# A change to a kernel

A Trainium2 kernel in raw Bass. Each change is traced through the code before it is run; then its result is given, and at the end why.

## The inputs

From the reference program:

~~~python
D_MODEL = 1024
BATCH = 1
SEQ = 512
DEPTH = 1
GRID_W = 64
CTX_LEN = 256
MIX_WIDTH = D_MODEL
HG_WIDTH = MIX_WIDTH // 2
HG_HEADS = 4
HG_KDIM = 128
HG_KEYS = HG_HEADS * HG_KDIM
HG_VDIM = HG_WIDTH // HG_HEADS
SC_WIDTH = MIX_WIDTH - HG_WIDTH
CONV_W = 3
CHUNK = 32
N_EXPERTS = 16
EC_CAPACITY = 2
EXPERT_DFF = 2 * D_MODEL
N_MOD = 6
EPS = 1e-6
IN_COLS = 3 * HG_KEYS + 2 * HG_WIDTH + 3 * SC_WIDTH
PLE_DIM = 256
NSA_HEADS = 8
NSA_GROUPS = 2
NSA_HPG = NSA_HEADS // NSA_GROUPS
HEAD_DIM = 64
CMP_LEN = 32
CMP_STRIDE = 16
CMP_HIDDEN = 256
SEL_LEN = 64
SEL_TOP = 16
WINDOW = 512
Q_BLOCK = 128
FORCE_SCORE = 1e4
CONV_CH = 512
CONV_WIDTH = 31
D_FF = 2816
FFN_CONV_WIDTH = 3
NEG = -1e30
NSA_Q = NSA_HEADS * HEAD_DIM
NSA_KV = 3 * 2 * NSA_GROUPS * HEAD_DIM
NSA_GATE = 3 * NSA_HEADS
CONV_IN = 2 * CONV_CH
MERGE = 2 * D_MODEL
N_IN = NSA_Q + NSA_KV + NSA_GATE + CONV_IN + MERGE
_drawn_inputs = setup_inputs
def setup_inputs(seed=0):
    out = dict(first_inputs(seed))
    for name, value in second_inputs(seed + 1).items():
        if name != "x":
            out[name + "_2"] = value
    return out
def setup_inputs(seed=0):
    import zlib
    import numpy as np
    out = dict(_drawn_inputs(seed))
    spreads = {}
    factors = {'ctx': 7.592,
     'c_ctx': 8.0,
     'norm_mix': 4.583,
     'norm_ffn': 7.118,
     'hg_norm': 8.0,
     'g_mix_2': 2.791,
     'cmp_pos_k_2': 24.063,
     'cmp_pos_v_2': 22.939,
     'conv_b_2': 4.027,
     'conv_ln_g_2': 2.899,
     'conv_ln_b_2': 8.0,
     'b_conv_out_2': 4.956,
     'ffn_conv_b_2': 4.112,
     'g_ple_2': 27.463}
    for name, (base, spread) in spreads.items():
        noise = np.random.default_rng([zlib.crc32(name.encode()), seed]).standard_normal(out[name].shape)
        drawn = base * np.exp(spread * noise) if base else spread * noise
        out[name] = jnp.asarray(drawn.astype(out[name].dtype))
    for name, factor in factors.items():
        out[name] = (out[name] * factor).astype(out[name].dtype)
    return out
~~~

## The kernel

This version passes the check below. Parts that the changes do not touch are left out, as marked.

~~~python
from contextlib import ExitStack
import concourse.bass as bass
from concourse import mybir
F32 = mybir.dt.float32
F32R = mybir.dt.float32r
I32 = mybir.dt.int32
ALU = mybir.AluOpType
ACT = mybir.ActivationFunctionType
AX = mybir.AxisListType
P = 128
T = 512
D = 1024
# ... lines 13 to 17 left out
SEMS = (
    "hi", "lo_v", "pe_gla",
    "pe_pre", "pe_ada", "pe_proj", "pe_scores", "pe_scan", "pe_inter", "pe_fill", "pe_mix", "pe_route", "pe_gather",
    "pe_up", "pe_down", "pe_comb", "pe_sq", "pe_z", "pe_cmp", "pe_att", "pe_val", "pe_mrg", "pe_ffn", "pe_ple", "pe_fin",
# ... lines 22 to 24 left out
    "a_fin1", "v_fin1", "v_norm", "u2h", "u2l_v", "a_z", "v_z", "taps", "a_cmp", "v_cmp", "a_att", "v_att", "g_att",
# ... lines 26 to 33 left out
def build_program(nc, I, out):
    ctx = ExitStack()
    with ctx:
# ... lines 37 to 43 left out
        def val(name, *key):
            return at.get((name, *key) if key else name, 1) if counting else at[(name, *key) if key else name]
# ... lines 46 to 53 left out
        low, high = lay("low", 0, M, F32), lay("high", M, NW - M, F32)
# ... lines 55 to 346 left out
        def sync(sp):
# ... lines 348 to 387 left out
                        sp.wait_ge(s["pe_proj"], val("pe_proj", "cgate", 1, 1))
                    sp.dma_start(ada_in[i], I["w_ada"][0][128 * k:128 * k + 128, 2048 + 1024 * q:3072 + 1024 * q]
                                 ).then_inc(s[f"g{i}"], 16)
            ada_pieces(0, 12)
            for c in range(2, N1 - 1):
                sp.wait_ge(s[freed(c - 2)[0]], val(*freed(c - 2)))
                load_chunk(c)
                if c < 5:
                    ada_pieces(*((12, 16), (16, 26), (26, 32))[c - 2])
            sp.wait_ge(s[freed(N1 - 3)[0]], val(*freed(N1 - 3)))
            load_chunk(N1 - 1)
            sp.wait_ge(s["pe_inter"], val("pe_inter", 1, 3))
            sp.wait_ge(s["a_fill"], val("a_fill"))
            sp.wait_ge(s["v_fill"], val("v_fill"))
            sp.wait_ge(s["g_y"], val("g_y"))
            for i in range(2):
                sp.dma_start(xres[:, 2 * i:2 * i + 2, :], x_v[:, 2 * i:2 * i + 2, :]).then_inc(s[f"x{i}"], 16)
            for n in range(NBLK):
                p, r = divmod(n, 24)
                e = 2 * p + r % 2
                if r < 16:
                    k = r % 8 // 2
                    src = I["w_up" if r > 7 else "w_gate"][0, e][256 * k:256 * k + 256, :]
                    src = src.rearrange("(p r) n -> p (r n)", p=P)
                else:
                    k = (r - 16) // 2
                    src = I["w_down"][0, e][512 * k:512 * k + 512, :].rearrange("(p r) n -> p (r n)", p=P)
                if n == 2:
                    sp.wait_ge(s["v_mix"], val("v_mix", "on", 3))
                    sp.wait_ge(s["pe_mix"], val("pe_mix", "xr", 3, 1))
                    sp.dma_start(once_x, src).then_inc(s["mx"], 16)
                    continue
                if n == 7:
                    sp.dma_start(once_y, src[:, 0:3072]).then_inc(s["my"], 16)
                    sp.dma_start(once_z, src[:, 3072:4096]).then_inc(s["my"], 16)
                    continue
                m = NTH[n]
                i = m % NSLOT
                if m >= NSLOT:
                    used = moe_used(RING[m - NSLOT])
                    sp.wait_ge(s[used[0]], val(*used))
                elif n == 3:
                    sp.wait_ge(s["pe_mix"], val("pe_mix", "res", 3))
                elif n == 5:
                    sp.wait_ge(s["pe_mix"], val("pe_mix", "res", 7))
                if n < NBLK - 4:
                    sp.dma_start(moe_slot[i], src).then_inc(s[f"m{i}"], 16)
                    continue
                sp.dma_start(moe_slot[i][:, 0:2048], src[:, 0:2048]).then_inc(s[f"m{i}"], 16)
                if r % 2:
                    for name, c0, c1 in (("mg", 2048, 4096),) if k == 2 else (("mh", 2048, 3072), ("mq", 3072, 4096)):
                        for e_ in range(2):
                            src = I["w_down"][0, 14 + e_][512 * k:512 * k + 512, :].rearrange("(p r) n -> p (r n)", p=P)
                            sp.dma_start(moe_slot[NTH[n - 1 + e_] % NSLOT][:, c0:c1], src[:, c0:c1]).then_inc(s[f"{name}{e_}"], 16)
            for c in range(N1, NC_):
                if c < N1 + 2:
                    sp.wait_ge(s["pe_down"], val("pe_down", 7, 1 + c - N1))
# ... lines 445 to 451 stand in the diff
            o_v = out[0].rearrange("(t p) d -> p t d", p=P)
            for t in (0, 2, 1, 3):
                name = "v_fin" if t > 1 else "a_fin"
                sp.wait_ge(s[name], val(name, "o", t))
                sp.dma_start(o_v[:, t, :], OUTT[:, t, :]).then_inc(s["out"], 16)
            sp.wait_ge(s["out"], 64)
        def moe_used(n):
            p, r = divmod(n // 2, 12)
            return ("pe_down", p, r - 8) if r >= 8 else ("pe_up", p, r // 4, r % 4)
        def freed(c):
            fixed = {ZF: ("pe_proj", "cgate", 0, 1), VI: ("pe_proj", "vctx", 1), ZB: ("pe_proj", "sigb", 3),
                     QC: ("pe_proj", "q", 3), GC: ("pe_proj", "gtok", 3), GATEC: ("pe_fill", "c", 3),
                     VC_: ("pe_fill", "v", 3), GATEB: ("pe_fill", "b", 3), WO: ("pe_mix", "res", 3),
                     WO + 1: ("pe_mix", "res", 7), CG: ("pe_z", "cg"), CV: ("pe_z", "ci", 3), KV: ("pe_z", "ct", 0),
                     KVG: ("pe_z", "ct", 2), Q2: ("pe_z", "q2", 3), CK1: ("pe_cmp", "rows"), CK1 + 1: ("pe_cmp", "rows"),
                     WO2: ("pe_mrg", "ya", 7), GA1: ("pe_mrg", "ga", 3), GA1 + 1: ("pe_mrg", "ga", 7),
                     CO2: ("pe_mrg", "yb", 7), GB1: ("pe_mrg", "gb", 3), GB1 + 1: ("pe_mrg", "gb", 7),
                     WO3: ("pe_mrg", "wo", 3), WO3 + 1: ("pe_mrg", "wo", 7), PLE: ("pe_ple", "e", 7),
                     PG: ("pe_ple", "pg", 3), PG + 1: ("pe_ple", "pg", 7)}
            if c in fixed:
                return fixed[c]
            if c < DN:
                return ("pe_ffn", "fv", 2 * (c - UP) + 1)
            h, i = divmod(c - DN, 3)
            return ("pe_ffn", "dn", h, KD[i][0] + KD[i][1] - 1)
        def tensor(pe):
            turn = {"order": list(range(8)), "i": 0}
            free, ready = {}, set()
            def after(b):
                if b in free:
                    pe.wait_ge(s[free[b][0]], val(*free[b]))
            def take(key, *reader):
                b = turn["order"][turn["i"] % len(turn["order"])]
                turn["i"] += 1
                after(b)
                free[b], bank_of[key] = reader, b
                return banks[b]
            def claim(b, key, *reader):
                after(b)
                free[b], bank_of[key] = reader, b
                return banks[b]
            def hold(key, *reader):
                o = take(key, *reader)
                i_ = turn["i"] % len(turn["order"])
                turn["order"] = [x_ for x_ in turn["order"][i_:] + turn["order"][:i_] if x_ != bank_of[key]]
                turn["i"] = 0
                return o
            def let_go(key):
                i_ = turn["i"] % len(turn["order"])
                turn["order"] = turn["order"][i_:] + turn["order"][:i_] + [bank_of[key]]
                turn["i"] = 0
            def weights(c, k, nk):
                q = ((k + 1) * 4 - 1) // nk
                for i in (q - 1, q):
                    if i >= 0 and (c, i) not in ready:
                        ready.add((c, i))
                        pe.wait_ge(s["lo_v"], val("lo_v", c, i))
# ... lines 509 to 520 left out
            def project(o, c, j, xh, xl, nk=8, m=128, ks=None):
                wh, wl = tiles(c, nk)
                z = slice(128 * j, 128 * j + m)
                for k in ks or range(nk):
                    weights(c, k, nk)
                    ins = three(o, wh[:, k, z], wl[:, k, z], xh[:, k, :], xl[:, k, :], k == 0, k == nk - 1)
                return ins
            def project_tokens(o, c, t, xh, xl):
                wh, wl = tiles(c, 8)
                z = slice(128 * t, 128 * t + 128)
                for k in range(8):
                    weights(c, k, 8)
# ... lines 533 to 570 left out
            def ctx_gate(c, d):
                wh, wl = tiles(c, 8)
                for h2 in range(2):
                    o = take(("cg", d, h2), "a_proj", "cg", d, h2)
                    pe.wait_ge(s["v_proj"], val("v_proj", "hc"))
                    for hh in range(2):
                        z = slice(256 * h2 + 128 * hh, 256 * h2 + 128 * hh + 128)
                        for k in range(8):
                            weights(c, k, 8)
# ... lines 580 to 597 left out
            for k in range(8):
# ... lines 599 to 604 left out
                weights(ZF, k, 8)
# ... lines 606 to 660 left out
            def gla(d):
# ... lines 662 to 666 left out
                def scored(t):
                    o = take(("sc", d, t), "v_gla", "sc", d, t)
                    z = slice(128 * t, 128 * t + 128)
                    for h in range(4):
                        ins = pe.matmul(o[:, 128 * h:128 * h + 128], gE[:, h, z], gD[:, h, z], start=True, stop=True)
                    up(ins, "pe_scores", d, t)
                scored(0)
                for t in range(4):
                    if t < 3:
                        scored(t + 1)
# ... lines 677 to 724 left out
            def wout(c, os_, js, ks, first, last_, *ready_key):
                wh, wl = tiles(c, 8)
                for k in ks:
                    weights(c, k, 8)
# ... lines 729 to 923 left out
            def four(c, os_, gen, xh, xl, between=()):
                wh, wl = tiles(c, 8)
                for k in range(8):
                    weights(c, k, 8)
# ... lines 928 to 942 left out
            for k in range(8):
                weights(CG, k, 8)
# ... lines 945 to 966 left out
            def columns(c, c0, m, i):
                o = take(("ct", i), "a_z", "ct", i)
                wh, wl = tiles(c, 8)
                for k in range(8):
                    weights(c, k, 8)
# ... lines 972 to 979 left out
            def scores(un, n):
                i, br = un // 2, un % 2
                ts_ = ([0, 1], [2], [3])[n]
                os_ = [take(("s", un, g, n), "v_att", "s", un, g, ts_[-1]) for g in range(2)]
# ... lines 984 to 989 left out
                up(ins, "pe_att", "s", un, n)
# ... lines 991 to 1038 left out
            def compressed():
                pe.wait_ge(s["v_cmp"], val("v_cmp", "kc"))
                for b in range(2):
                    o = take(("pc", 1), "v_att", "pc", 3) if b else claim(1, ("pc", 0), "v_att", "pc", 1)
                    for t in (2 * b, 2 * b + 1):
                        for i in range(4):
                            o4 = o[:, 256 * (t % 2):256 * (t % 2) + 256].rearrange("p (g i c) -> p g i c", g=2, i=4)
                            ins = pe.matmul(o4[:, :, i, :], q2[:, i, 128 * t:128 * t + 128], KC, start=True, stop=True)
                    up(ins, "pe_att", "pc", b)
            def compressed_turned():
                for g in range(2):
                    name = "v_att" if g else "a_att"
                    o = take(("pcT", g), name, "pcT", g)
                    pe.wait_ge(s["v_att"], val("v_att", "pcn"))
                    up(turn_blocks(o, [pcs[:, t, 128 * g:128 * g + 128] for t in range(4)]), "pe_att", "pcT", g)
            def turned(un, g):
                Pb = scored_at(un)
                pe.wait_ge(s["g_att"], val("g_att", un, g, 3))
                for n, kts in enumerate(([0], [1], [2, 3])):
                    reader = "turned_v" if n == 1 else "turned_a"
                    o = take(("pT", un, g, n), reader, un, g, n)
                    blocks = [(kt, t) for kt in kts for t in range(kt, 4)]
                    up(turn_blocks(o, [Pb[:, 1280 * g + off[t] + 128 * kt:1280 * g + off[t] + 128 * kt + 128]
                                       for kt, t in blocks]), "pe_att", "pT", un, g, n)
            def compressed_values(i):
                pe.wait_ge(s["v_att"], val("v_att", "pcT", 1))
                pe.wait_ge(s["a_att"], val("a_att", "pcT", 0))
                pe.wait_ge(s["v_cmp"], val("v_cmp", "vc"))
                for g in range(2):
                    ins = pe.matmul(banks[i % 2][64 * g:64 * g + 64, :], VC[32 * i:32 * i + 32, g, :],
                                    pcT[32 * i:32 * i + 32, g, :], start=False, stop=False, skip_group_check=True)
                if i == 0:
                    up(ins, "pe_cmp", "values")
            def values(un):
                i, br = un // 2, un % 2
                Tb, ob = PTr[un % 2], (un // 2) % 2
                if br == 0:
                    after(ob)
                    free[ob] = ("ol", i)
                elif i:
                    compressed_values(i)
                for kt in range(4):
                    n = min(kt, 2)
                    reader = "turned_v" if n == 1 else "turned_a"
                    for g in range(2):
                        pe.wait_ge(s[reader], val(reader, un, g, n))
                        ins = pe.matmul(banks[ob][64 * g:64 * g + 64, 128 * kt:512], VS[:, br, kt, 64 * g:64 * g + 64],
                                        Tb[:, 1280 * g + offk[kt]:1280 * g + offk[kt] + 512 - 128 * kt],
                                        start=br == 0 and kt == 0, stop=False, skip_group_check=True)
                up(ins, "pe_val", un)
            hidden_rows()
            for un in range(8):
                turned(un, 0)
                if un == 0:
                    hidden_turned()
                    pe.wait_ge(s["a_z"], val("a_z", "q2", 3))
                if un == 1:
# ... lines 1096 to 1113 stand in the diff
            for d in range(8):
                wh, wl = tiles(WO2, 4)
                o = take(("ya", d), "a_mrg", "ya", d)
                z = slice(128 * d, 128 * d + 128)
                for i in range(4):
                    weights(WO2, i, 4)
                    pe.wait_ge(s["ol"], val("ol", i))
                    ins = three(o[:, :], wh[:, i, z], wl[:, i, z], OH[:, i, :], OL[:, i, :], i == 0, i == 3)
                up(ins, "pe_mrg", "ya", d)
            for d in range(8):
                c, j = GA1 + d // 4, d % 4
                o = take(("ga", d), "a_mrg", "ga", d)
                if d == 0:
                    for k in range(8):
                        u2_ready(2, k)
                up(project(o[:, :], c, j, U2H, U2L), "pe_mrg", "ga", d)
            for d in range(8):
                o = take(("gb", d), "a_mrg", "gb", d)
                up(project(o[:, :], GB1 + d // 4, d % 4, U2H, U2L), "pe_mrg", "gb", d)
                if d == 2:
                    o = take(("mu",), "v_mrg", "xc", 3)
                    pe.wait_ge(s["v_mrg"], val("v_mrg", "mean", 3))
                    up(pe.matmul(o[:, :], onesC, csq[:, 0, :], start=True, stop=True), "pe_mrg", "mu")
                if d == 4:
                    o = take(("var",), "a_mrg", "var")
                    pe.wait_ge(s["v_mrg"], val("v_mrg", "vs", 3))
                    up(pe.matmul(o[:, :], onesC, csq[:, 0, :], start=True, stop=True), "pe_mrg", "var")
            for d in range(8):
                wh, wl = tiles(CO2, 4)
                o = take(("yb", d), "v_mrg", "gy", d)
                z = slice(128 * d, 128 * d + 128)
                pe.wait_ge(s["v_mrg"], val("v_mrg", "cl"))
                for i in range(4):
                    weights(CO2, i, 4)
                    ins = three(o[:, :], wh[:, i, z], wl[:, i, z], CH[:, i, :], CL[:, i, :], i == 0, i == 3)
                up(ins, "pe_mrg", "yb", d)
            up(four(WO3, [take(("wo", d), "xt", "wo", d) for d in range(4)], 0, U2H, U2L), "pe_mrg", "wo", 3)
            for j in range(4):
                o = take(("wo", 4 + j), "xt", "wo", 4 + j)
                up(project(o[:, :], WO3 + 1, j, U2H, U2L), "pe_mrg", "wo", 4 + j)
            os_ = [take(("fg" if j < 2 else "fv", j % 2), "v_ffn", "sfg" if j < 2 else "sfv", j % 2) for j in range(4)]
            up(four(UP, os_, 3, V2H, V2L, ((square_sum, 3, "a_ffn", "ln"),)), "pe_ffn", "fv", 1)
            for c in range(1, 11):
                for j in range(2):
                    t = 2 * c + j
                    for n, part in enumerate(("fg", "fv")):
                        o = take((part, t), "v_ffn", "s" + part, t)
                        up(project(o[:, :], UP + c, 2 * n + j, V2H, V2L), "pe_ffn", part, t)
            for h in range(2):
                os_ = [take(("dn", 4 * h + j), "xt", "dn", 4 * h + j) for j in range(4)]
                for i, (k0, nk) in enumerate(KD):
                    c = DN + 3 * h + i
                    wh, wl = tiles(c, nk)
                    for k in range(nk):
                        kk = k0 + k
                        n = 22 * h + kk
                        xh, xl = gh[n % 4]
                        weights(c, k, nk)
# ... lines 1172 to 1219 left out
        def scalar(a):
# ... lines 1221 to 1460 left out
            for w_ in range(2):
                a.wait_ge(s["v_z"], val("v_z", "kcr", w_))
                for g in range(2):
                    for l2 in range(2):
                        ins = copy(kcat[w_][64 * l2:64 * l2 + 64, g, 0:512 - l2], ct[w_][64 * g:64 * g + 64, l2:512])
                up(ins, "a_z", "kcat", w_)
            def plain(i, m):
                a.wait_ge(s["pe_z"], val("pe_z", "ct", i))
                if i < 2:
                    a.wait_ge(s["a_z"], val("a_z", "kcat", i))
                up(copy(ct[i][0:m, :], bank("ct", i)[0:m, :]), "a_z", "ct", i)
            a_divide(a, KVG)
            plain(0, 128)
            a_divide(a, Q2)
            plain(1, 128)
            plain(2, 24)
            def queries(i):
                a.wait_ge(s["pe_z"], val("pe_z", "q2", i))
                up(a.activation(q2[:, i, :], bank("q2", i)[:, :], ACT.Copy, scale=0.125), "a_z", "q2", i)
            def exps(un, g):
                Pb, nm, su = scored_at(un), st[un % 4][:, 0:8], st[un % 4][:, 8:16]
                a.wait_ge(s["v_att"], val("v_att", "nm", un))
                for t in range(4):
                    o = Pb[:, 1280 * g + off[t]:1280 * g + off[t] + 128 * (t + 1)]
                    j = 4 * g + t
                    up(a.activation(o, o, ACT.Exp, bias=nm[:, j:j + 1], scale=rt[:, t:t + 1], accum_out=su[:, j:j + 1]),
                       "a_att", "s", un, g, t)
            def turned(un, g):
                for n, kt, m in ((0, 0, 4), (2, 2, 3)):
                    a.wait_ge(s["pe_att"], val("pe_att", "pT", un, g, n))
                    if un > 1:
                        a.wait_ge(s["pe_val"], val("pe_val", un - 2))
                    o = PTr[un % 2][:, 1280 * g + offk[kt]:1280 * g + offk[kt] + 128 * m]
                    up(copy(o, bank("pT", un, g, n)[:, 0:128 * m]), "turned_a", un, g, n)
            def high_output(i):
                a.wait_ge(s["pe_val"], val("pe_val", 2 * i + 1))
                if i == 0:
                    a.wait_ge(s["pe_cmp"], val("pe_cmp", "values"))
                up(copy(OH[:, i, :], banks[i % 2][:, :]), "oh", i)
            queries(0)
            a.wait_ge(s["v_z"], val("v_z", "tk", 2))
            up(a.activation(flat(GT), flat(GT), ACT.Sigmoid), "a_z", "gt")
            queries(1)
            exps(0, 0)
            queries(2)
            exps(0, 1)
            exps(1, 0)
            queries(3)
            exps(1, 1)
            exps(2, 0)
            a.wait_ge(s["pe_cmp"], val("pe_cmp", "rows"))
            up(a.activation(hrow, bank("cm")[:, 0:256], ACT.Gelu_apprx_tanh), "a_cmp", "rows")
            for un in range(8):
                turned(un, 0)
                if un == 0:
                    a.wait_ge(s["pe_cmp"], val("pe_cmp", "hid"))
# ... lines 1517 to 1535 stand in the diff
            for d in range(8):
                a.wait_ge(s["pe_mrg"], val("pe_mrg", "ya", d))
                up(copy(YAo[:, d, :], bank("ya", d)[:, :]), "a_mrg", "ya", d)
                if d == 1:
                    a_divide(a, GA1)
            for d in range(8):
                a.wait_ge(s["pe_mrg"], val("pe_mrg", "ga", d))
                if d > 1:
                    a.wait_ge(s["v_mrg"], val("v_mrg", "ga", d - 2))
                up(a.activation(ytmp[d % 2], bank("ga", d)[:, :], ACT.Sigmoid), "a_mrg", "ga", d)
                if d in (1, 5):
                    a_divide(a, GA1 + 1 if d == 1 else GB1)
            for d in range(8):
                a.wait_ge(s["pe_mrg"], val("pe_mrg", "gb", d))
                up(a.activation(YB[d], bank("gb", d)[:, :], ACT.Sigmoid), "a_mrg", "gb", d)
                if d == 1:
                    a_divide(a, GB1 + 1)
                if d == 3:
                    for j in range(4):
                        a.wait_ge(s["v_mrg"], val("v_mrg", "xc", j))
                        up(a.activation(csq[:, j, :], CO[:, j, :], ACT.Square), "a_mrg", "csq", j)
                if d == 4:
                    a.wait_ge(s["pe_mrg"], val("pe_mrg", "var"))
                    up(a.activation(rs2, bank("var")[:, :], ACT.Ln, bias=epst), "a_mrg", "var")
                    a.wait_ge(s["a_mrg"], val("a_mrg", "var"))
                    up(a.activation(rs2, rs2, ACT.Exp, scale=-0.5), "a_mrg", "rs2")
                    a_divide(a, CO2)
                    for j in range(4):
                        a.wait_ge(s["v_mrg"], val("v_mrg", "xn", j))
                        up(a.activation(CO[:, j, :], CO[:, j, :], ACT.Silu, scale=col["ln_g"][:, j:j + 1],
                                        bias=col["ln_b"][:, j:j + 1]), "a_mrg", "co", j)
                    a.wait_ge(s["a_mrg"], val("a_mrg", "co", 3))
                    up(copy(CH, CO), "a_mrg", "ch")
            for d in range(8):
                a.wait_ge(s["v_mrg"], val("v_mrg", "gm", d))
                up(copy(U2H[:, d, :], YAo[:, d, :]), "a_mrg", "m", d)
                if d < 4:
                    a_divide(a, WO3, [d])
            a_divide(a, WO3 + 1)
            def gained(gen, d, gain, name):
                a.wait_ge(s["xt"], val("xt", name, d))
                up(a.activation(V2H[:, d, :], XT[:, d, :], ACT.Copy, scale=gain[:, d:d + 1]), "u2h", gen, d)
            for d in range(8):
                gained(3, d, col["g_ffn"], "wo")
                square(3, d, ("wo", d))
                if d == 3:
                    a_divide(a, UP)
            a_divide(a, UP + 1)
            inverse_root(rstd3, 3, "a_ffn")
            def centre_tap(part, o, t, n):
                a.wait_ge(s["v_ffn"], val("v_ffn", "s" + part, t))
                if t > 1:
                    a.wait_ge(s["v_ffn"], val("v_ffn", "gf", t - 2))
                up(a.activation(o, scaled_up[part], ACT.Identity, scale=col["fcw2"][:, n:n + 1],
                                bias=col["fcb"][:, n:n + 1]), "a_ffn", part, t)
            def hidden_high(n):
# ... lines 1592 to 1654 left out
        def vector(v):
            def bank(*key):
                return banks[bank_of[key]] if key in bank_of else banks[0]
            def own_wait(name):
                v.wait_ge(s[name], max(1, so_far(name)))
# ... lines 1660 to 2091 left out
            def conv_taps(n):
                for _ in range(n):
                    j, s_ = divmod(tap[0], 31)
                    tap[0] += 1
                    if s_ == 0:
                        ins = v.tensor_scalar(CO[:, j, :], CI[:, j, :], cw2[:, 120 + j:121 + j], col["conv_b"][:, j:j + 1],
                                              ALU.mult, ALU.add)
                    else:
                        k = 4 * (30 - s_) + j
                        v.wait_ge(s["taps"], val("taps", j, s_ - 1))
                        ins = v.scalar_tensor_tensor(out=CO[:, j, s_:], in0=CI[:, j, :T - s_], scalar=cw2[:, k:k + 1],
                                                     in1=CO[:, j, s_:], op0=ALU.mult, op1=ALU.add)
                    up(ins, "taps", j, s_)
# ... lines 2105 to 2108 left out
            for j in range(4):
# ... lines 2110 to 2112 left out
                own_wait("v_z")
                up(v.tensor_tensor(CI[:, j, :], CI[:, j, :], CO[:, j, :], ALU.mult), "v_z", "cm", j)
                own_wait("v_z")
                if j:
                    conv_taps(3)
                if j == 1:
                    v_divide(v, KV)
            def to_tokens(i, o, m):
                v.wait_ge(s["pe_z"], val("pe_z", "tk", i))
                up(v.tensor_tensor(o, v3(bank("tk", i)[:, 0:4 * m], 4), rt.unsqueeze(2).to_broadcast([P, 4, m]), ALU.mult),
                   "v_z", "tk", i)
            def scaled(o, key, m=P):
                v.wait_ge(s["pe_z"], val("pe_z", *key))
                return v.tensor_tensor(o, bank(*key)[0:m, :], rr[0:m, :], ALU.mult)
            def key_rows(br):
                v.wait_ge(s["pe_z"], val("pe_z", "kz", br))
                up(v.tensor_tensor(KR[:, br, :], bank("kz", br)[:, :], rr, ALU.mult), "v_z", "kz", br)
            up(scaled(ct[0], ("kcat", 0)), "v_z", "kcr", 0)
            conv_taps(4)
            up(scaled(ct[1], ("kcat", 1)), "v_z", "kcr", 1)
            conv_taps(5)
            key_rows(0)
            v_divide(v, KVG)
            v.wait_ge(s["a_z"], val("a_z", "kcat", 1))
            v.wait_ge(s["v_z"], val("v_z", "pad"))
            for w_, pos in enumerate((col["pos_k"], col["pos_v"])):
                for m in range(16):
                    ins = v.tensor_scalar(RB[w_][:, m, :, 0:31], kcat[w_][:, :, 2 * m:2 * m + 481:16], pos[:, m:m + 1], None,
                                          ALU.add)
                up(ins, "v_z", "rb", w_)
            conv_taps(3)
            key_rows(1)
            to_tokens(0, VS[:, 0, :, :], 128)
            conv_taps(6)
            v_divide(v, Q2)
            conv_taps(4)
            to_tokens(1, VS[:, 1, :, :], 128)
            to_tokens(2, GT, 24)
            conv_taps(8)
            def scored(un, n):
                Pb, nm = scored_at(un), st[un % 4][:, 0:8]
                v.wait_ge(s["pe_att"], val("pe_att", "s", un, n))
                if un > 3 and n == 0:
                    v.wait_ge(s["pe_att"], val("pe_att", "pT", un - 4, 1, 2))
                for g in range(2):
                    for t in ([0, 1], [2], [3])[n]:
                        N, c0, j = 128 * (t + 1), 128 * (t == 1), 4 * g + t
                        o = Pb[:, 1280 * g + off[t]:1280 * g + off[t] + N]
                        up(v.tensor_tensor_reduce(o, bank("s", un, g, n)[:, c0:c0 + N], causal[:, 512 - N:512], 1.0, -3e38,
                                                  ALU.add, ALU.max, nm[:, j:j + 1]), "v_att", "s", un, g, t)
            def shifts(un):
                nm = v3(st[un % 4][:, 0:8], 2)
                own_wait("v_att")
                up(v.tensor_tensor(nm, nm, nrt.unsqueeze(1).to_broadcast([P, 2, 4]), ALU.mult), "v_att", "nm", un)
            def weights(un, g):
                su, ri = st[un % 4][:, 8:16], st[un % 4][:, 16:24]
# ... lines 2169 to 2182 stand in the diff
                own_wait("v_att")
                up(v.tensor_tensor(pj, pj, mx.unsqueeze(2).to_broadcast([P, 32, 32]), ALU.subtract), "v_att", "pcs")
            def compressed_weights():
                v.wait_ge(s["a_att"], val("a_att", "pc"))
                up(v.tensor_reduce(sm, pj, AX.X, ALU.add), "v_att", "psm")
                own_wait("v_att")
                up(v.tensor_scalar(sm, sm, 1e-30, None, ALU.max), "v_att", "psg")
                own_wait("v_att")
                up(v.reciprocal(sm, sm), "v_att", "psr")
                own_wait("v_att")
                v.wait_ge(s["a_z"], val("a_z", "gt"))
                up(v.tensor_tensor(v3(sm, 4), v3(sm, 4), GT[:, :, 0:8], ALU.mult), "v_att", "pst")
                own_wait("v_att")
                up(v.tensor_tensor(pj, pj, sm.unsqueeze(2).to_broadcast([P, 32, 32]), ALU.mult), "v_att", "pcn")
            def turned(un, g):
                v.wait_ge(s["pe_att"], val("pe_att", "pT", un, g, 1))
                if un > 1:
                    v.wait_ge(s["pe_val"], val("pe_val", un - 2))
                o = PTr[un % 2][:, 1280 * g + offk[1]:1280 * g + offk[1] + 384]
                up(v.tensor_copy(o, bank("pT", un, g, 1)[:, 0:384]), "turned_v", un, g, 1)
            def low_output(i):
                v.wait_ge(s["oh"], val("oh", i))
                up(v.tensor_tensor(OL[:, i, :], banks[i % 2][:, :], OH[:, i, :].bitcast(F32), ALU.subtract), "ol", i)
            for un in range(3):
# ... lines 2207 to 2225 stand in the diff
                if un == 0:
                    v.wait_ge(s["pe_cmp"], val("pe_cmp", "o"))
                    for g in range(2):
                        ins = v.tensor_copy(KC[64 * g:64 * g + 64, g, :], bank("cmo")[64 * g:64 * g + 64, 0:32])
                    up(ins, "v_cmp", "kc")
# ... lines 2231 to 2256 stand in the diff
                normed(2, d, gain12, rr)
                if d:
                    normed_rest(2, d - 1)
            normed_rest(2, 7)
            conv_taps(3)
            v_divide(v, GA1)
            conv_taps(13)
            for d in range(8):
                v.wait_ge(s["a_mrg"], val("a_mrg", "ga", d))
                up(v.tensor_tensor(YAo[:, d, :], YAo[:, d, :], ytmp[d % 2], ALU.mult), "v_mrg", "ga", d)
                if d in (1, 5):
                    v_divide(v, GA1 + 1 if d == 1 else GB1)
                conv_taps(3 if d < 7 else 2)
            conv_taps(124 - tap[0])
            v.wait_ge(s["taps"], val("taps", 3, 30))
            for j in range(1, 4):
                up(v.tensor_tensor(csq[:, 0, :], CO[:, 0, :] if j == 1 else csq[:, 0, :], CO[:, j, :], ALU.add), "v_mrg", "mean", j)
                own_wait("v_mrg")
            v_divide(v, GB1 + 1)
            v.wait_ge(s["pe_mrg"], val("pe_mrg", "mu"))
            for j in range(4):
                up(v.tensor_tensor(CO[:, j, :], CO[:, j, :], bank("mu")[:, :], ALU.subtract), "v_mrg", "xc", j)
            for j in range(1, 4):
                v.wait_ge(s["a_mrg"], val("a_mrg", "csq", j))
                if j > 1:
                    own_wait("v_mrg")
                up(v.tensor_tensor(csq[:, 0, :], csq[:, 0, :], csq[:, j, :], ALU.add), "v_mrg", "vs", j)
            v.wait_ge(s["a_fin1"], val("a_fin1", "r1"))
            for d in range(8):
                up(v.scalar_tensor_tensor(out=XT[:, d, :], in0=XT[:, d, :], scalar=col["norm_final"][:, d:d + 1], in1=r1,
                                          op0=ALU.mult, op1=ALU.mult), "v_z", "x2", d)
            v.wait_ge(s["a_mrg"], val("a_mrg", "rs2"))
            for j in range(4):
                up(v.tensor_tensor(CO[:, j, :], CO[:, j, :], rs2, ALU.mult), "v_mrg", "xn", j)
            v_divide(v, CO2)
            v.wait_ge(s["a_mrg"], val("a_mrg", "ch"))
            up(v.tensor_tensor(CL, CO, CH.bitcast(F32), ALU.subtract), "v_mrg", "cl")
            def merged_rest(d):
                v.wait_ge(s["a_mrg"], val("a_mrg", "m", d))
                up(v.tensor_tensor(U2L[:, d, :], YAo[:, d, :], U2H[:, d, :].bitcast(F32), ALU.subtract), "v_mrg", "ml", d)
            for d in range(8):
                v.wait_ge(s["pe_mrg"], val("pe_mrg", "yb", d))
                up(v.scalar_tensor_tensor(out=YB[d], in0=bank("yb", d)[:, :], scalar=col["b_co"][:, d:d + 1], in1=YB[d],
                                          op0=ALU.add, op1=ALU.mult), "v_mrg", "gy", d)
                own_wait("v_mrg")
                up(v.tensor_tensor(YAo[:, d, :], YAo[:, d, :], YB[d], ALU.add), "v_mrg", "gm", d)
                if d:
                    merged_rest(d - 1)
                if d in (1, 2, 3, 4):
                    v_divide(v, WO3, [d - 1])
            merged_rest(7)
            v_divide(v, WO3 + 1)
            def gained(gen, d, gain):
                v.wait_ge(s["u2h"], val("u2h", gen, d))
                up(v.scalar_tensor_tensor(out=V2L[:, d, :], in0=XT[:, d, :], scalar=gain[:, d:d + 1],
                                          in1=V2H[:, d, :].bitcast(F32), op0=ALU.mult, op1=ALU.subtract), "u2l_v", gen, d)
# ... lines 2313 to 2428 left out
        def gpsimd(g):
# ... lines 2430 to 2469 left out
            def weights(un, g_):
                Pb, ri = scored_at(un), st[un % 4][:, 16:24]
                i, br = un // 2, un % 2
                g.wait_ge(s["v_att"], val("v_att", "ri", un, g_))
                if un == 0:
                    g.wait_ge(s["a_z"], val("a_z", "gt"))
                for t in range(4):
                    o = Pb[:, 1280 * g_ + off[t]:1280 * g_ + off[t] + 128 * (t + 1)]
                    j, gi = 4 * g_ + t, 8 * (1 + br) + 4 * g_ + i
                    up(g.tensor_scalar(o, o, ri[:, j:j + 1], GT[:, t, gi:gi + 1], ALU.mult, ALU.mult), "g_att", un, g_, t)
            for un in range(8):
                weights(un, 0)
                weights(un, 1)
# ... lines 2483 to 2514 left out
~~~

## The check

Each version is built for the chip and then run in the instruction-level simulator with its race detector on. The run must end, and the outputs must be finite and agree with the reference within bounds. A version can fail by a data race, a semaphore race, a deadlock, NaN or inf, wrong values, a read of memory that it has not written, or a refusal by the build. The simulator fills memory that was never written with NaN and refuses most reads of bytes that still belong to an earlier tile.

## Change 1, to the kernel above

~~~diff
--- before.py
+++ after.py
@@ -445,7 +445,7 @@
                 elif c != CK1 + 1:
                     sp.wait_ge(s[freed(c - 2)[0]], val(*freed(c - 2)))
                 if c == GA1:
-                    sp.wait_ge(s["pe_val"], val("pe_val", 6))
+                    sp.wait_ge(s["pe_att"], val("pe_att", "pT", 7, 1, 2))
                 load_chunk(c)
                 if c == UP:
                     sp.dma_start(ptok, I["p_2"][0, 0].rearrange("(t p) d -> p t d", p=P)).then_inc(s["ptok"], 16)
@@ -1096,18 +1096,17 @@
                     compressed()
                 if un < 5:
                     scores(un + 3, 0)
+                if un:
+                    values(un - 1)
+                if un == 4:
+                    compressed_values(0)
                 turned(un, 1)
                 if un == 0:
                     second_layer()
-                if un == 2:
+                if un == 3:
                     compressed_turned()
                 if un < 5:
                     scores(un + 3, 1)
-                if un:
-                    values(un - 1)
-                if un == 3:
-                    compressed_values(0)
-                if un < 5:
                     scores(un + 3, 2)
             values(7)
             turn["order"], turn["i"] = list(range(8)), 0
@@ -1517,19 +1516,19 @@
                     up(copy(HID.rearrange("p h w g n -> p (h w g n)"), bank("cmT")[:, 0:256]), "a_cmp", "hid")
                 elif un < 6:
                     exps(un + 2, 0)
-                if un == 1:
+                if un == 2:
                     a.wait_ge(s["v_att"], val("v_att", "pcs"))
                     up(a.activation(flat(pcs), flat(pcs), ACT.Exp), "a_att", "pc")
                 turned(un, 1)
-                if un == 2:
+                if un == 3:
                     a.wait_ge(s["pe_att"], val("pe_att", "pcT", 0))
                     up(copy(pcT[:, 0, :], bank("pcT", 0)[:, :]), "a_att", "pcT", 0)
                 if un < 6:
                     exps(un + 2, 1)
                 if un in (2, 3, 4, 5):
                     a_divide(a, WO2, [un - 2])
-                if un in (3, 4, 6):
-                    high_output(un // 2 - 1)
+                if un in (4, 5, 6):
+                    high_output(un - 4)
             high_output(3)
             for d in range(8):
                 normed(2, d)
@@ -2169,14 +2168,15 @@
                 v.wait_ge(s["a_att"], val("a_att", "s", un, g, 3))
                 up(v.reciprocal(ri[:, 4 * g:4 * g + 4], su[:, 4 * g:4 * g + 4]), "v_att", "ri", un, g)
             pj = pcs.rearrange("p t (j c) -> p (t j) c", j=8)
-            def compressed():
+            def compressed_logits():
                 for t in range(4):
                     v.wait_ge(s["pe_att"], val("pe_att", "pc", t // 2))
                     b = bank("pc", t // 2)[:, 256 * (t % 2):256 * (t % 2) + 256]
                     up(v.scalar_tensor_tensor(out=v3(pcs[:, t, :], 8), in0=v3(b, 8), scalar=rt[:, t:t + 1],
                                               in1=cmask[:, t, :].unsqueeze(1).to_broadcast([P, 8, 32]),
                                               op0=ALU.mult, op1=ALU.add), "v_att", "pc", t)
-                own_wait("v_att")
+            def compressed():
+                v.wait_ge(s["v_att"], val("v_att", "pc", 3))
                 up(v.tensor_reduce(mx, pj, AX.X, ALU.max), "v_att", "pcm")
                 own_wait("v_att")
                 up(v.tensor_scalar(mx, mx, NEG / 10, None, ALU.max), "v_att", "pcg")
@@ -2207,19 +2207,20 @@
                 for n in range(3):
                     scored(un, n)
                 shifts(un)
+                if un:
+                    weights(un - 1, 0)
+                    weights(un - 1, 1)
                 if un < 2:
                     conv_taps(4)
-                    weights(un, 0)
-                    weights(un, 1)
             conv_taps(2)
             for un in range(8):
                 turned(un, 0)
+                if un == 1:
+                    compressed_logits()
+                if un < 5:
+                    scored(un + 3, 0)
                 if un > 1:
                     conv_taps(1)
-                if un < 5:
-                    scored(un + 3, 0)
-                if un == 1:
-                    compressed()
                 if un < 6:
                     weights(un + 2, 0)
                 turned(un, 1)
@@ -2231,26 +2232,25 @@
                     for i in range(4):
                         ins = v.tensor_copy(flat(VC[32 * i:32 * i + 32, :, :]), bank("cmo")[0:32, 128:256])
                     up(ins, "v_cmp", "vc")
-                if un > 1:
-                    conv_taps(1)
                 if un < 5:
                     scored(un + 3, 1)
+                    scored(un + 3, 2)
+                    shifts(un + 3)
                 if un == 1:
+                    compressed()
+                if un == 2:
                     compressed_weights()
-                if un == 2:
+                if un == 3:
                     v.wait_ge(s["pe_att"], val("pe_att", "pcT", 1))
                     up(v.tensor_copy(pcT[:, 1, :], bank("pcT", 1)[:, :]), "v_att", "pcT", 1)
-                if un < 5:
-                    scored(un + 3, 2)
-                    shifts(un + 3)
                 if un < 6:
                     weights(un + 2, 1)
-                if un in (3, 4, 6):
-                    low_output(un // 2 - 1)
+                if un in (4, 5, 6):
+                    low_output(un - 4)
                 if un > 3:
                     v_divide(v, WO2, [un - 4])
                 if un > 1:
-                    conv_taps(2 if un < 4 else 1 if un < 5 else 3)
+                    conv_taps(2 if un < 5 else 4)
             low_output(3)
             v.wait_ge(s["pe_val"], val("pe_val", 7))
             for d in range(8):
~~~

### Trace

1. The diff in order.
- Sync queue: the wait before chunk GA1 moves from `pe_val` 6 to `pe_att` ("pT", 7, 1, 2).
- Tensor: `values(un - 1)` moves ahead of `turned(un, 1)`; `compressed_values(0)` goes from un 3 to un 4, `compressed_turned` from un 2 to un 3. Banks 0, 1 and the ring.
- Scalar: Exp of `pcs` at un 2, copy of `pcT[:, 0]` at un 3, `high_output(0..2)` at un 4, 5, 6.
- Vector: `compressed` split into logits and the rest; prologue `weights` one unit later; `scored`, `shifts`, `pcT`, `low_output` and tap counts reordered.

2. GA1 load. Can it overwrite bytes that `values(6)` still reads? On the tensor queue at un 7 the order is now `turned(7,0)`, `values(6)`, `turned(7,1)`. The skill's TensorE page says matmuls complete in program order, so the increment of ("pT", 7, 1, 2) follows `values(6)` and all the transposes of unit 7. The old wait covered the same two sets in the opposite order. Neither wait covers `values(7)`. Closed.

3. Output banks. Bank 0 receives `values(0)` (start), `values(1)`, then `compressed_values(0)` at un 4. At un 4 `values(3)` runs first and writes bank 1 only, including `compressed_values(1)`. The next start in bank 0 is `values(4)` at un 5, after `after(0)` with `free[0] = ("ol", 0)`. The bits of bank 0 stay set in between, so `start=False` accumulates.

4. Is the drain of bank 0 ordered? `high_output(0)` waits `pe_val` 1 and `pe_cmp` "values", issued at tensor un 4. `low_output(0)` waits `oh` 0. Tensor un 5 then waits `ol` 0. Scalar reaches it at un 4 after `turned(4,1)` and `exps(6,1)`; vector reaches it after `scored(7,2)`, `shifts(7)` and `weights(6,1)`. Each needs only tensor work of un 4 or earlier, so no cycle.

5. Bank 1: `claim(1, ("pc",0), ...)` has reader `v_att` ("pc", 1), met in `compressed_logits` at vector un 1. `values(2)` at tensor un 3 waits for it. `values(3)` completes at un 4; `high_output(1)` and `low_output(1)` at un 5; `values(6)` waits `ol` 1 at tensor un 7. `high_output(2)` at un 6 waits `pe_val` 5, issued at tensor un 6 before `turned(6,1)`. The last, i = 3, follows `values(7)`.

6. `PTr` reuse: `turned(un)` on both copy engines waits `pe_val` un-2, which the tensor queue issues during un-1. For un 2 that is `values(0)` at tensor un 1, whose inputs are `turned_a` and `turned_v` of unit 0. Both come in iteration 0.

7. Compressed chain. Tensor un 1: `compressed()` before `scores(4,0)`. Vector un 1: logits before `scored(4,0)`, the same order. `compressed` starts with a wait on `v_att` ("pc", 3), replacing the removed own wait, so the reduce sees all four logit writes. Vector un 1 then raises "pcs" before `weights(3,1)`, whose `exps(3,1)` is in scalar un 1 and no longer behind the "pcs" wait. Scalar un 2 waits "pcs" after `exps(4,0)` and raises "pc"; vector un 2 waits it in `compressed_weights` after `shifts(5)`. Tensor un 3 waits "pcn". All point backwards.

8. Does the ring deadlock at un 3? Tensor takes pcT 0 and pcT 1, then `scores(6,1)` and `scores(6,2)`, four banks. Vector now runs `scored(6,1)` and `scored(6,2)` before it copies pcT 1. A collision would need one of those four takes to reuse the pcT 1 bank. With banks 0 and 1 kept out, the ring has six banks and reuse is at distance six; even a ring of five leaves the four takes clear. The ring setup is in omitted lines. The pcT 0 bank is read by scalar directly after `turned(3,1)`, which waits on none of the later scores.

9. The other ring reuses, at distance six: pcT 0 takes over `turned_a(3,0,2)` and pcT 1 takes over `scores(6,0)` g 0; `scores(6,1)` takes over `scores(6,0)` g 1 and `turned_a(3,1,0)`, and `scores(6,2)` takes over `turned_v(3,1,1)` and `turned_a(3,1,2)`. All their readers precede the dependent waits on their own queues. Correction for completeness at un 1: pc 1 is a ring take, read by logits before vector touches `scored(4,0)`; the next five takes find readers from `turned(1,0)` or earlier.

10. Statistics slots. `scored(un+3)` writes `nm` of slot (un-1)%4; its last readers `exps(un-1)` were waited on by `weights(un-1,1)`. At un 3, unit 6 uses slot 2, last held by unit 2, finished in iteration 0. `ri` of unit un+2 replaces that of un-2: vector has already passed `turned(un,0)`, which depends on `g_att` of unit un and so on gpsimd past un-2. Score storage keeps its wait on ("pT", un-4, 1, 2).

11. Prologue. `scored(0)`, `shifts(0)`; then `scored(1)`, `shifts(1)`, `weights(0,*)`; then unit 2 and `weights(1,*)`. Unit 2 is weighted in loop iteration 0 as before. Scalar `exps(2,0)` needs `nm` 2, raised before `weights(1,*)`; `exps(1,*)` needs `nm` 1. The tensor-side prologue is omitted, but its visible score banks wait on vector's `scored`, which only comes earlier relative to `weights`.

12. Taps. Loop before: 4+4+3+5+5+5 = 26; after: 3+3+3+5+5+5 = 24. `conv_taps(124 - tap[0])` takes up the two, and the mean waits `taps` (3, 30). Each tap waits its predecessor, so values are unchanged.

13. `pcT[:, 0]` and `pcT[:, 1]` are written at un 3; their first reader, `compressed_values(1)` inside `values(3)` at tensor un 4, waits both. `VC` comes from vector un 0 and is waited on.

14. Weighing: the riskiest place is the pcT 1 copy behind `scored(6,2)`, closed by only four takes lying between. The next is the moved GA1 wait, closed by in-order matmul completion. No fault is found; the forecast is a pass, with residual doubt over the omitted ring setup.

Verdict before the run: it passes the check (chance of passing: 88 in 100).

### Result

The version passed the check. It also gave the right result on a Trainium2 chip.

## Why change 1 passed

A near version failed with a data race:

~~~text
RaceCondition: Single-core race (core 0)
WRITE(f_0_4096) without proper synchronization with prior op READ(low) which is PE instruction #4669, but this WRITE is only synchronized with PE instructions through #4668. The current op is SDMA packets on HWDGE queue of SP (qSPDynamicHW) engines 0,1,2,3,4,5,6,7,8,9,10,11,12,13,14,15 (#298 on engine 0).
Prior Instruction I-11574 :  PE Matmult wait:S[s_turned_a]>=27 out=[dt.float32@bank4_set:[[512, 128], [1, 128]]] in=[dt.float32@low_set+16384:[[24832, 128], [1, 128]], dt.float32@low_set+1280:[[24832, 128], [1, 128]]] start_tensor_calc=True stop_tensor_calc=True is_transpose=True tile_size=(128, 128) tile_position=(0, 0) 
[cut]
~~~

From that version to this one:

~~~diff
--- before.py
+++ after.py
@@ -446,5 +446,5 @@
                     sp.wait_ge(s[freed(c - 2)[0]], val(*freed(c - 2)))
                 if c == GA1:
-                    sp.wait_ge(s["pe_val"], val("pe_val", 6))
+                    sp.wait_ge(s["pe_att"], val("pe_att", "pT", 7, 1, 2))
                 load_chunk(c)
                 if c == UP:
~~~

The place most likely to break is the load of chunk GA1. The tensor queue in iteration 7 now runs `turned(7, 0)`, `values(6)`, `turned(7, 1)`, because `values(un - 1)` stands before `turned(un, 1)`. The transposes of `turned(7, 1)` read unit 7's probabilities, and the load overwrites bytes of that memory.

The line that keeps it right is `sp.wait_ge(s["pe_att"], val("pe_att", "pT", 7, 1, 2))`. That increment is attached to the last transpose of unit 7. The skill's TensorE page states that matmuls complete in program order, so it also covers `values(6)` and every earlier transpose.

The near version kept `val("pe_val", 6)`. Its message shows a DMA WRITE(`f_0_4096`) on the SP queue against a READ(`low`) by PE #4669, with `is_transpose=True`, synchronized only through #4668. #4668 is likely the last matmul of `values(6)` and #4669 the first transpose of `turned(7, 1)`. Its wait, `turned_a` >= 27, fits: each unit adds four, so 27 is (6, 1, 0), whose bank is taken again six takes later. In the kernel before the change `values(6)` came after `turned(7, 1)`, so `pe_val` 6 covered those reads. The deciding rule, that a load must be ordered after every earlier read of its bytes by a compute engine, comes from the code and the message.

The trace in hindsight. Step 2 decided it: it ordered `turned(7,0)`, `values(6)`, `turned(7,1)` and showed that the new wait covers both reader sets. Recounted: 26 taps before and 24 after; four ring takes after pcT 1; reuse at distance six. Steps 8 and 9 rested on the left-out ring setup, and step 11 on the left-out tensor prologue. The near message's `turned_a` >= 27 supports distance six at unit 7, and the passing run settles the remaining doubt for this build in the simulator; the chip run gave the right result. Step 14 ranked the pcT 1 copy above the GA1 wait, while the near run shows GA1 to be the sharper risk.

To carry over. When work is reordered on one queue, check each wait in another queue that used the later item's increment to cover the earlier one as well, above all before a load that reuses the bytes both read.
